# A change to a kernel

A Trainium2 kernel in raw Bass. Each change is traced through the code before it is run; then its result is given, and at the end why.

## The inputs

From the reference program:

~~~python
D_MODEL = 1024
BATCH = 1
SEQ = 512
DEPTH = 2
DEC_BATCH = 8
DEC_SEQ = 1
PAST_LEN = 256
PAGE_SIZE = 128
N_EVEN = (DEPTH + 1) // 2
N_ODD = DEPTH // 2
H_A = 4
DK_A = 64
DV_A = 2 * DK_A
Q_BLOCK = 128
H_B = 4
DK_B = 64
DV_B = 128
MLSTM_CHUNK = 128
GATE_CAP = 15.0
D_RNN = 1280
N_BLK = 5
BW = D_RNN // N_BLK
CONV_W = 4
LRU_C = 8.0
D_FF = -(-8 * D_MODEL // (3 * 256)) * 256
ALPHA = (2.0 * DEPTH) ** 0.25
BETA = (8.0 * DEPTH) ** -0.25
ALIBI_SLOPES = np.array([2.0 ** (-8.0 * (h + 1) / H_A) for h in range(H_A)], np.float32)
EVEN_SIZES = [H_A * 2 * DK_A, H_A * 2 * DK_A, H_A * DV_A, H_B * DK_B, H_B * DK_B, H_B * DV_B, H_B * DV_B, H_B, H_B]
EVEN_SPLITS = np.cumsum(EVEN_SIZES)[:-1].tolist()
P_EVEN = sum(EVEN_SIZES)
D_MIX_EVEN = H_A * DV_A + H_B * DV_B
kernel_name = "hybrid_diffattn_mlstm_rglru_decoder_step"
~~~

The reference program's inputs, by name, type and shape:

~~~text
x_prompt: float32 [1, 512, 1024]
x_sample: float32 [8, 1, 1024]
cache_k: float32 [1, 20, 128, 4, 2, 64]
cache_v: float32 [1, 20, 128, 4, 128]
state_C: float32 [1, 8, 4, 128, 64]
state_n: float32 [1, 8, 4, 64]
state_m: float32 [1, 8, 4]
state_h: float32 [1, 8, 1280]
state_conv: float32 [1, 8, 3, 1280]
page_table: int32 [8, 2]
c_prompt: float32 [1, 1024]
c_sample: float32 [8, 1024]
w_ada: float32 [2, 1024, 6144]
b_ada: float32 [2, 6144]
ln_g: float32 [2, 2, 1024]
ln_b: float32 [2, 2, 1024]
w_in_even: float32 [1, 1024, 3080]
w_out_even: float32 [1, 1024, 1024]
lam: float32 [1, 4, 64]
attn_norm_g: float32 [1, 128]
mlstm_norm_g: float32 [1, 4, 128]
b_i: float32 [1, 4]
b_f: float32 [1, 4]
w_in_odd: float32 [1, 1024, 2560]
w_out_odd: float32 [1, 1280, 1024]
conv_w: float32 [1, 4, 1280]
conv_b: float32 [1, 1280]
w_a: float32 [1, 5, 256, 256]
b_a: float32 [1, 1280]
w_x: float32 [1, 5, 256, 256]
b_x: float32 [1, 1280]
lru_lambda: float32 [1, 1280]
w_ffn_in: float32 [2, 1024, 5632]
w_ffn_out: float32 [2, 2816, 1024]
~~~

## The kernel

This version passes the check below. Parts that the changes do not touch are left out, as marked.

~~~python
from contextlib import ExitStack
import math
import numpy as np
import concourse.bass as bass
from concourse import mybir
F32 = mybir.dt.float32
F32R = mybir.dt.float32r
I32 = mybir.dt.int32
ACT = mybir.ActivationFunctionType
ALU = mybir.AluOpType
AX = mybir.AxisListType
P = 128
# ... lines 13 to 15 left out
NS = 8
HALF = 256
HS = NS // 2
HT = HALF + HS
H = 4
DK = 64
DV = 128
DR = 1280
KR = DR // P
# ... lines 25 to 28 left out
NPG = 2
NPOOL = 20
E_COLS = 3072
# ... lines 32 to 35 left out
NRAW, NSPLIT, NGRP = 4, 2, 4
SLOT = 2048
STEPS, ADA_EARLY = 18, 6
C_ID, C_MASK, C_DIST, C_SEL, C_COMB, C_SLOPE, C_DROW, C_ADA = 0, 128, 640, 1152, 2176, 2240, 2241, 2498
C_SELV = 2507
C_END = 2571
# ... lines 42 to 64 left out
def plan():
    st, use, order = {}, {}, []
    def one(*keys):
        for key in keys:
            use[key] = one.g
            one.g += 1
    one.g = 0
# ... lines 72 to 76 left out
        st[name] = s
# ... lines 78 to 97 left out
    for s in range(STEPS):
# ... lines 99 to 107 left out
        one(("mod", ADA_EARLY + s))
        if s < 15:
            one(("S", s + 1))
        if 1 <= s < 17:
            one(("T", s - 1))
        one(("sel", ADA_EARLY + s - 1))
# ... lines 114 to 121 stand in the diff
    one(("lnm", 0), ("lnq", 0))
    def ffn(l):
        for hf in range(2):
            stage(f"fi{l}{hf}", 11, 8, 256, 2)
            stage(f"fo{l}{hf}", 8, 11, 128, 1)
        one(("lnm", 2 * l + 1), ("lnq", 2 * l + 1))
# ... lines 128 to 137 left out
def trunk(nc, a, o):
    st, use, order = plan()
# ... lines 140 to 158 left out
    with ExitStack() as ctx:
        def sb(name, shape, dt=F32):
            return ctx.enter_context(nc.sbuf_tensor(name, shape, dt))
        def sem(name):
            return ctx.enter_context(nc.semaphore(name))
# ... lines 164 to 167 left out
        cn = sb("cn", [P, C_END])
# ... lines 169 to 173 left out
        OT = sb("OT", [P, KR, 40])
        sp8 = sb("sp8", [P, 4, KR])
        bT = sb("bT", [P, 101])
        gA = sb("gA", [P, 1])
        neglam = sb("neglam", [P, 1])
        ones = sb("ones", [P, P])
        onesD = sb("onesD", [P, P])
        epsc = sb("epsc", [P, 1])
        stmp = sb("stmp", [P, 2, HS])
# ... lines 183 to 189 stand in the diff
        ident = cn[:, C_ID:C_ID + P]
        base = (nc.sbuf_base + 31) // 32 * 32 if not callable(nc.sbuf_base) else None
        HTB = 2 * HT * 4
# ... lines 193 to 198 stand in the diff
        O_L = 40 * HTB
        accS, accQ = at("accS", [P, 2, HT], O_L), at("accQ", [P, 2, HT], O_L + HTB)
        sqb = [at(f"sqb{i}", [P, 2, HT], O_L + (2 + i) * HTB) for i in range(2)]
        mu, tv, rstd = (at(n, [P, 2, HT], O_L + (2 + i) * HTB) for i, n in enumerate(["mu", "tv", "rstd"]))
        db = [at(f"db{i}", [P, 2, HT], O_L + (5 + i) * HTB) for i in range(2)]
        nb = [at(f"nb{i}", [P, 2, HT], O_L + (7 + i) * HTB) for i in range(2)]
# ... lines 205 to 211 left out
        proj = at("proj", [P, 24, 2, HT], 0)
        O_M = O_U
        def am(name, shape, off, dt=F32):
            n = 4
            for x in shape[1:]:
                n *= x
            assert O_M + off + n <= O_L + 12 * HTB, name
# ... lines 219 to 237 stand in the diff
        ktok = am("ktok", [P, 4, 512], 20480)
        Sb = [at(f"Sb{i}", [P, 2, 512], 8 * HTB + i * 4096) for i in range(2)]
        Wb = [am(f"Wb{i}", [P, 512], 44960 + i * 2048) for i in range(2)]
# ... lines 241 to 265 stand in the diff
        gT = at("gT", [P, KR, 2, HT], 0)
        rT = at("rT", [P, KR, 2, HT], 10 * HTB)
        xr = at("xr", [P, KR, 3 + SEQ], 10 * HTB)
        XH, XL = at("XH", [P, KR, 2, HT], 20 * HTB, F32R), at("XL", [P, KR, 2, HT], 30 * HTB, F32R)
        aT, qT = at("aT", [P, KR, 2, HT], 20 * HTB), at("qT", [P, KR, 2, HT], 30 * HTB)
        YH, YL = at("YH", [P, KR, 2, HT], 20 * HTB, F32R), at("YL", [P, KR, 2, HT], 30 * HTB, F32R)
# ... lines 272 to 280 left out
        raw_loaded = [sem(f"raw_loaded{i}") for i in range(NRAW)]
        hi_done, lo_done = sem("hi_done"), sem("lo_done")
        filled = sem("psum_filled")
        freed = [sem(f"psum_freed{i}") for i in range(NGRP)]
        consts_loaded, x_loaded, small_loaded = sem("consts_loaded"), sem("x_loaded"), sem("small_loaded")
        memset_done = sem("memset_done")
        silu_c, c_hi, c_lo = sem("silu_c"), sem("c_hi"), sem("c_lo")
        dve_step, act_step, pool_step = sem("dve_step"), sem("act_step"), sem("pool_step")
        d_ready, n_ready, u_ready = sem("d_ready"), sem("n_ready"), sem("u_ready")
        uhi_ready, ulo_ready, x_ready = sem("uhi_ready"), sem("ulo_ready"), sem("x_ready")
        z_ready, sq_ready, acc_step = sem("z_ready"), sem("sq_ready"), sem("acc_step")
        mu_ready, var_ready, sd_ready = sem("mu_ready"), sem("var_ready"), sem("sd_ready")
        sil_ready, h_ready, hhi_ready, hlo_ready = sem("sil_ready"), sem("h_ready"), sem("hhi_ready"), sem("hlo_ready")
        evac = sem("proj_evacuated")
        act_q, dve_q = sem("act_answer"), sem("dve_ask")
        exq, pxq = sem("score_arg_ready"), sem("score_exp_ready")
        pt_ready, cm_ready = sem("pt_ready"), sem("cm_ready")
        for_pe = sem("dve_for_pe")
# ... lines 299 to 306 stand in the diff
        for_store = sem("dve_for_store")
        stored = sem("stored")
        rm_sq, rm_sd, rm_in, mix_hi, mix_lo = sem("rms_sq"), sem("rms_sd"), sem("rms_in"), sem("mix_hi"), sem("mix_lo")
        mx_ready = sem("mixed_ready")
        xr_ready, cv0, cv_ready, xch, xcl = sem("xr_ready"), sem("conv_first"), sem("conv_ready"), sem("xc_hi"), sem("xc_lo")
        i_ready, ix_ready, a_ready, q_ready, sqrt_ready = sem("i_ready"), sem("ix_ready"), sem("a_ready"), sem("q_ready"), sem("sqrt_ready")
        y_ready, yhi_ready, ylo_ready = sem("y_ready"), sem("yhi_ready"), sem("ylo_ready")
        y_stored, c_loaded, rsq_used, rr_ready = sem("y_stored"), sem("c_loaded"), sem("rsq_used"), sem("rr_ready")
        out_ready = sem("out_ready")
        zero_ready = sem("history_zero")
        block = ctx.enter_context(nc.Block())
        def ps(g):
            return psum[g % NGRP]
        def wait_filled(eng, g):
            eng.wait_ge(filled, g + 1)
        def free(ins, g):
            ins.then_inc(freed[g % NGRP], 1)
        def chain(eng, s):
            n = [0]
            def link(ins):
                n[0] += 1
                ins.then_inc(s, 1)
                eng.wait_ge(s, n[0])
            return link
        landed = {}
        def settled(eng, s, n=1):
            landed[s] = landed.get(s, 0) + n
            eng.wait_ge(s, landed[s])
        def tok(t):
            return t[:, :, 0:HALF]
        def smpl(t):
            return t[:, :, HALF:HT]
# ... lines 339 to 356 left out
                return a["w_in_odd"][0].rearrange("(k p) (c m) -> c p k m", p=P, m=256)
            if n in ("wa", "wx"):
                w = a["w_a" if n == "wa" else "w_x"][0].rearrange("n r m -> (n r) m")
                return w.rearrange("(k p) (c m) -> c p k m", p=P, m=P)
            return a["w_out_odd"][0].rearrange("(k p) (c m) -> c p k m", p=P, m=P)
# ... lines 362 to 369 stand in the diff
                if b >= 2:
                    sp.wait_ge(k_used, b - 1)
                for g in range(NPG):
                    pg = page(b, g)
# ... lines 374 to 390 stand in the diff
        @block.sync
        def _(sp):
            def load(s, c, it=None):
                gc = s.c0 + c
                slot = gc % NRAW
                if gc >= NRAW:
                    sp.wait_ge(lo_done, gc - NRAW + 1 + (0 if it is None else it * NRAW))
                v = weight_view(s)
                if s.name[:2] == "fi":
                    src = v[bass.ds(c + it * NRAW, 1)].rearrange("a p k g m -> (a p) k g m") if it is not None else v[c]
                    dst = raw[slot][:].rearrange("p (k g m) -> p k g m", k=8, g=2)
                    for g in range(2):
                        sp.dma_start(dst[:, :, g], src[:, :, g]).then_inc(raw_loaded[slot], 16)
                else:
                    src = v[bass.ds(c + it * NRAW, 1)].rearrange("a p k m -> (a p) k m") if it is not None else v[c]
                    dst = raw[slot][:, 0:s.k * s.m].rearrange("p (k m) -> p k m", m=s.m)
                    kh = s.k // 2
                    sp.dma_start(dst[:, 0:kh], src[:, 0:kh]).then_inc(raw_loaded[slot], 16)
                    sp.dma_start(dst[:, kh:], src[:, kh:]).then_inc(raw_loaded[slot], 16)
            sp.dma_start(cn[:], a["consts"]).then_inc(consts_loaded, 16)
            sp.dma_start(xtok[:], a["x_prompt"][0].rearrange("(b p) d -> p b d", p=P)).then_inc(x_loaded, 16)
            for s in order:
                if s.name == "gate":
                    gc = s.c0
                    sp.wait_ge(lo_done, gc - NRAW + 1)
                    dst = raw[gc % NRAW][:, 0:64].rearrange("p (k g m) -> p k g m", k=8, g=2)
                    src = a["w_in_even"][0][:, E_COLS:E_COLS + 8].rearrange("(k p) (g m) -> p k g m", p=P, g=2)
                    for g in range(2):
                        sp.dma_start(dst[:, :, g], src[:, :, g]).then_inc(raw_loaded[gc % NRAW], 16)
# ... lines 420 to 433 left out
            for tb in range(4):
                sp.wait_ge(out_ready, 3 + tb)
                sp.dma_start(o["y_prompt"][0][tb * P:(tb + 1) * P], ytok[tb][:]).then_inc(y_stored, 16)
            sp.wait_ge(out_ready, 7)
            sp.dma_start(o["y_sample"].rearrange("b t d -> (b t) d"), ysamp[0:NS]).then_inc(y_stored, 16)
            sp.wait_ge(y_stored, 16 * 5)
        @block.gpsimd
        def _(pool):
# ... lines 442 to 446 left out
            pool.memset(epsc[:], EPS).then_inc(memset_done, 1)
            settled(pool, memset_done)
            n = [0]
            def small(dst, src):
                pool.dma_start(dst, src).then_inc(small_loaded, 16)
# ... lines 452 to 469 left out
            def store(dst, src):
                pool.dma_start(dst, src).then_inc(stored, 16)
                stores[0] += 1
# ... lines 473 to 478 left out
            pool.wait_ge(for_store, 1)
            store(o["m_prompt"][0, 0].rearrange("(h e) -> h e", e=1), rowc[0:4, 1, SEQ - 1:SEQ])
            pool.wait_ge(stored, 16 * stores[0])
# ... lines 482 to 492 left out
            pool.wait_ge(for_store, 2)
            store(o["C_prompt"][0, 0].rearrange("h v k -> v h k"), Cst[:])
            store(o["n_prompt"][0].rearrange("a h k -> a (h k)"), nst[0:1].rearrange("p h k -> p (h k)"))
            pool.wait_ge(stored, 16 * stores[0])
            pool.wait_ge(for_store, 3)
            pool.memset(np8[:], 0.0).then_inc(region_p, 1)
# ... lines 499 to 510 stand in the diff
                if r == 0:
                    pool.wait_ge(stored, 16 * mid_stores)
                for t in range(KD):
                    pool.wait_ge(z_ready, 8 * r + t + 1)
                    k = 16 * r + 2 * t
# ... lines 516 to 529 left out
            def ln_center(r):
                pool.wait_ge(mu_ready, r + 1)
                for t in range(KD):
                    if t >= 2:
                        pool.wait_ge(n_ready, 8 * r + t - 1)
                    pool.tensor_tensor(db[t % 2][:], xT[:, t], mu[:], ALU.subtract).then_inc(d_ready, 1)
# ... lines 536 to 549 left out
            pool.wait_ge(stored, 16 * stores[0])
        def middle_act(act, link, hi):
            act.wait_ge(evac, 24)
            nc.scalar.activation(proj[:, 20:24], proj[:, 20:24], ACT.Sigmoid).then_inc(act_q, 1)
# ... lines 554 to 558 left out
            nc.scalar.activation(rows[0:4, 0], ps(g)[0:4, :, 0:HT], ACT.Tanh, scale=1.0 / 15.0,
                                 bias=sml[0:4, 8:9]).then_inc(act_q, 1)
# ... lines 561 to 565 left out
            nc.scalar.activation(rows[0:4, 2], rows[0:4, 2], ACT.Ln, bias=1.0).then_inc(act_q, 1)
# ... lines 567 to 582 left out
            def unit_exp(u):
                n = (u % 4 + 1) * P
                act.wait_ge(pb_ready, u + 1)
                for j in range(2):
                    ins = nc.scalar.activation(Sb[u % 2][:, j, 0:n], Sb[u % 2][:, j, 0:n], ACT.Exp,
                                               bias=st8[u % 2][:, j:j + 1], accum_out=st8[u % 2][:, 2 + j:3 + j])
                    ins.then_inc(smax_ready, 1)
                    settled(act, smax_ready)
            def head_rows(h):
# ... lines 592 to 594 left out
                if h >= 2:
                    act.wait_ge(for_pe, h + 2)
# ... lines 597 to 599 left out
            def head_state_weights(h):
                nc.scalar.activation(ncT[:], cmB[h % 2][:, 0, SEQ - 1:SEQ], ACT.Copy, scale=-1.0).then_inc(cm_ready, 1)
                settled(act, cm_ready)
                if h >= 1:
                    act.wait_ge(for_pe, h + 3)
                nc.scalar.activation(wl[:], acol[:, :, h], ACT.Exp, bias=ncT[:]).then_inc(cm_ready, 1)
                settled(act, cm_ready)
            def decay(k):
# ... lines 608 to 610 left out
                nc.scalar.activation(Ex[k % 2][:, 0:n], Ex[k % 2][:, 0:n], ACT.Exp, scale=-1.0,
                                     bias=acol[:, quarter, h:h + 1]).then_inc(pxq, 1)
# ... lines 613 to 621 left out
            act.wait_ge(for_store, 1)
            for s_ in range(STEPS):
# ... lines 624 to 627 left out
                    unit_exp(s_)
                    decay(s_)
                if s_ >= 1:
                    hi(ada.c0 + ADA_EARLY + s_ + 1)
                if 1 <= s_ < 17:
                    unit_wT(s_ - 1)
# ... lines 634 to 639 stand in the diff
            nc.scalar.activation(sm8[0:NS, 24:28], sm8[0:NS, 0:4], ACT.Exp, scale=-1.0).then_inc(act_q, 1)
            settled(act, act_q)
            act.wait_ge(dve_q, 6)
# ... lines 643 to 660 stand in the diff
                    act.wait_ge(freed[g % NGRP], g // NGRP + 1)
                else:
                    act.wait_ge(mx_ready, t - 3)
                nc.scalar.activation(MH[:, t], mxb[t % 2][:], ACT.Identity).then_inc(mix_hi, 1)
                settled(act, mix_hi)
        def cm_sem(ins):
# ... lines 667 to 670 left out
        def _(act):
            link = chain(act, act_step)
            def hi(c):
# ... lines 674 to 679 left out
                if s.name == "gate":
                    src = raw[c % NRAW][:, 0:64].rearrange("p (k g m) -> p k g m", k=8, g=2)
                    dst = whi[c % 2][:, 0:1024].rearrange("p (k g m) -> p k g m", k=8, m=32)[:, :, 0:2, 0:4]
# ... lines 683 to 700 left out
            nc.scalar.activation(cH[:, :, 0:9], ps(use["tc"])[:, 0, 0:72].rearrange("p (k c) -> p k c", c=9),
                                 ACT.Identity).then_inc(c_hi, 1)
# ... lines 703 to 712 left out
            nc.scalar.activation(sp8[:, 1], sp8[:, 1], ACT.Ln, bias=1.0).then_inc(act_q, 1)
            settled(act, act_q)
            def split_u(q):
                r = q - 1
                for t in range(KD):
                    if r >= 0:
                        act.wait_ge(n_ready, 8 * r + t + 1)
                        lt = lnT if r == 3 else lnA
                        nc.scalar.activation(xT[:, t], nb[t % 2][:], ACT.Identity, scale=lt[:, t, r:r + 1],
                                             bias=lt[:, t, 4 + r:5 + r]).then_inc(x_ready, 1)
                        settled(act, x_ready)
                    if q < 4:
                        act.wait_ge(u_ready, 8 * q + t + 1)
                        nc.scalar.activation(UH[:, t], ub[t % 2][:], ACT.Identity).then_inc(uhi_ready, 1)
                        settled(act, uhi_ready)
            def squares(r, t):
# ... lines 729 to 731 left out
                nc.scalar.activation(sqb[t % 2][:], xT[:, t], ACT.Square).then_inc(sq_ready, 1)
                settled(act, sq_ready)
            def ln_sqrt(r):
                act.wait_ge(var_ready, r + 1)
                nc.scalar.activation(tv[:], tv[:], ACT.Sqrt).then_inc(sd_ready, 1)
                settled(act, sd_ready)
            def ffn(l):
                for hf in range(2):
                    s = st[f"fi{l}{hf}"]
                    for c in range(s.n):
# ... lines 742 to 751 left out
                        if l == 1 and hf == 0 and c == 0:
                            act.wait_ge(stored, 16 * count["rows_stored"])
                        nc.scalar.activation(HH[:, c], hb[c % 2][:], ACT.Identity).then_inc(hhi_ready, 1)
# ... lines 755 to 758 left out
                        if hf == 1 and c >= 1:
                            squares(2 * l + 1, c - 1)
                squares(2 * l + 1, KD - 1)
                ln_sqrt(2 * l + 1)
            split_u(0)
            for c in range(12):
# ... lines 765 to 770 stand in the diff
                    squares(0, 2 * c - 2)
                    squares(0, 2 * c - 1)
            squares(0, 6)
            squares(0, 7)
            ln_sqrt(0)
# ... lines 776 to 779 left out
            for c in range(s.n):
                hi(s.c0 + c + 2)
                for m in range(2):
# ... lines 783 to 788 left out
                    else:
                        t -= KR
                        act.wait_ge(xr_ready, t + 1)
                        nc.scalar.activation(tok(xc[:, t]), xr[:, t, 0:SEQ].rearrange("p (a b) -> p a b", a=2),
                                             ACT.Identity, scale=OT[:, t, 32:33],
                                             bias=OT[:, t, 36:37]).then_inc(cv0, 1)
                        settled(act, cv0)
            for t in range(KR):
                act.wait_ge(cv_ready, 1)
                nc.scalar.activation(XH[:, t], xc[:, t], ACT.Identity).then_inc(xch, 1)
                settled(act, xch)
            for w, col in (("wa", 37), ("wx", 38)):
                s = st[w]
                for c in range(2):
                    for b in range(5):
# ... lines 804 to 806 left out
                        if w == "wa":
                            if g == s.g0:
                                act.wait_ge(for_store, 8)
# ... lines 810 to 820 left out
            act.wait_ge(xcl, KR)
            act.wait_ge(ix_ready, KR)
            act.wait_ge(freed[(st["wx"].g0 + 9) % NGRP], (st["wx"].g0 + 9) // NGRP + 1)
            for t in range(KR):
# ... lines 825 to 828 left out
                nc.scalar.activation(isb[t % 2][:], aT[:, t], ACT.Square).then_inc(a_ready, 1)
                settled(act, a_ready)
            for t in range(KR):
                act.wait_ge(q_ready, t + 1)
                nc.scalar.activation(qT[:, t], qT[:, t], ACT.Sqrt).then_inc(sqrt_ready, 1)
                settled(act, sqrt_ready)
            for t in range(KR):
                act.wait_ge(y_ready, t + 1)
                nc.scalar.activation(YH[:, t], ysb[t % 2][:], ACT.Identity).then_inc(yhi_ready, 1)
# ... lines 838 to 848 left out
        def middle_dve(dve, link, lo, modulation_rows, select, modulation_sums):
            v = nc.vector
            v.tensor_copy(smp[:, 0:20].rearrange("p t (a b) -> p t a b", a=2), proj[:, 0:20, :, HALF:HT]).then_inc(for_pe, 1)
            settled(dve, for_pe)
            v.tensor_scalar(sml[0:4, 8:9], bgi[0:4, 0:1], 1.0 / 15.0, None, ALU.mult).then_inc(dve_q, 1)
# ... lines 854 to 879 left out
            v.tensor_copy(rows[0:4, 5, 0, 8:16].rearrange("p (a b) -> p a b", a=2), smpl(x_f)).then_inc(for_pe, 1)
# ... lines 881 to 895 left out
            v.memset(sml[:, 10:11], 0.0).then_inc(for_store, 1)
# ... lines 897 to 936 left out
            def state_keys(h):
# ... lines 938 to 940 left out
                v.tensor_tensor(kw[:], bkv[:, :, 512 + h * DK:512 + (h + 1) * DK],
                                wl[:].unsqueeze(2).broadcast_to([P, 4, DK]), ALU.mult).then_inc(pt_ready, 1)
                settled(dve, pt_ready)
            def head_end(h):
# ... lines 945 to 958 left out
                v.memset(sml[:, 10:11], 0.0).then_inc(for_pe, 1)
# ... lines 960 to 981 left out
            v.memset(sml[:, 10:11], 0.0).then_inc(for_store, 1)
            settled(dve, for_store)
            v.memset(sml[:, 10:11], 0.0).then_inc(region_q, 1)
            settled(dve, region_q)
            v.memset(sml[:, 10:11], 0.0).then_inc(for_store, 1)
# ... lines 987 to 989 left out
            for i, key in enumerate(("stokA", "stokB")):
                g = use[key]
                wait_filled(dve, g)
                free(v.tensor_copy(stok[0:NS, i * 1024:(i + 1) * 1024], ps(g)[0:NS].rearrange("p a b -> p (a b)")), g)
                dve.wait_ge(freed[g % NGRP], g // NGRP + 1)
# ... lines 995 to 1016 stand in the diff
            link(v.tensor_reduce(sm8[0:NS, 44:48], np8[0:NS, 256:512].rearrange("p (r d) -> p r d", d=DK), AX.X, ALU.add))
            sel8 = cn[0:NS, C_SEL:C_SEL + 1024].rearrange("p (b m) -> p b m", b=8)
            link(v.tensor_tensor(s8[0:NS, 0:64].rearrange("p (b r) -> p b r", b=8), sel8[:, :, 0:8],
                                 sm8[0:NS, 40:48].unsqueeze(1).broadcast_to([NS, 8, 8]), ALU.mult))
# ... lines 1021 to 1026 stand in the diff
            link(v.tensor_tensor(sm8[0:NS, 16:20], ig, sm8[0:NS, 0:4], ALU.subtract))
            v.tensor_tensor(sm8[0:NS, 20:24], sm8[0:NS, 4:8], sm8[0:NS, 0:4], ALU.subtract).then_inc(dve_q, 1)
            settled(dve, dve_q)
            q_, k_ = stok[0:NS, 1536:1792], stok[0:NS, 1792:2048]
            link(v.tensor_tensor(np8[0:NS, 256:512], q_, k_, ALU.mult))
            link(v.tensor_reduce(sm8[0:NS, 28:32], np8[0:NS, 256:512].rearrange("p (h k) -> p h k", h=H), AX.X, ALU.add))
# ... lines 1033 to 1052 left out
            v.memset(sml[:, 10:11], 0.0).then_inc(for_store, 1)
            settled(dve, for_store)
            v.memset(sml[:, 10:11], 0.0).then_inc(for_pe, 1)
# ... lines 1056 to 1064 left out
            v.tensor_scalar(t32[0:64, 0, 0:1], t32[0:64, 0, 2:3], -1.0, None, ALU.mult).then_inc(dve_q, 1)
# ... lines 1066 to 1068 left out
            v.tensor_scalar(Pq[0:64], Pq[0:64], t32[0:64, 0, 3:4], None, ALU.mult).then_inc(for_pe, 1)
# ... lines 1070 to 1072 left out
            v.tensor_copy(wTs[:], ps(g)[:, 0, 0:96].rearrange("p (a b) -> p a b", a=3)).then_inc(for_pe, 1)
            settled(dve, for_pe)
            dve.wait_ge(for_pe, 11)
            free(v.tensor_copy(sml[0:1, 11:12], ps(g)[0:1, 0, 0:1]), g)
            dve.wait_ge(freed[g % NGRP], g // NGRP + 1)
            def hb_view(x):
# ... lines 1079 to 1084 stand in the diff
                                 t32[:, 0].rearrange("p (h b) -> p h b", h=H), ALU.add))
            free(v.tensor_copy(sml[0:1, 11:12], ps(g)[0:1, 0, 0:1]), g)
            dve.wait_ge(freed[g % NGRP], g // NGRP + 1)
            link(v.tensor_copy(proj[:, 0:4, :, HALF:HT], t32[:, 1].rearrange("p (h a b) -> p h a b", h=H, a=2)))
            g = use["pk"]
            wait_filled(dve, g)
# ... lines 1091 to 1093 left out
            bv = smp[:, 16:20].rearrange("p h b -> p b h")
            tt = t32[:].rearrange("p a (b h) -> p a b h", h=H)
            link(v.tensor_tensor(tt[:, 0], bv, pks[:, :, 8:12], ALU.mult))
            link(v.tensor_tensor(tt[:, 1], CqS[:], pks[:, :, 12:16], ALU.mult))
            link(v.tensor_tensor(tt[:, 0], tt[:, 0], tt[:, 1], ALU.add))
            for hf in range(2):
# ... lines 1100 to 1118 stand in the diff
                v.tensor_tensor(ML[:, t], mxb[t % 2][:], MH[:, t].bitcast(F32), ALU.subtract).then_inc(mix_lo, 1)
                settled(dve, mix_lo)
            for t in range(8):
                g = use[("rb", t)]
                wait_filled(dve, g)
                src = proj[:, t] if t < 4 else proj[:, 12 + t]
# ... lines 1125 to 1127 left out
                if t >= 4:
                    v.tensor_tensor(mxb[t % 2][:], mxb[t % 2][:], proj[:, 16 + t], ALU.mult).then_inc(mx_ready, 1)
# ... lines 1130 to 1134 left out
        def _(dve):
            link = chain(dve, dve_step)
            v = nc.vector
            def lo(c):
# ... lines 1139 to 1142 left out
                if s.name == "gate":
                    src = raw[c % NRAW][:, 0:64].rearrange("p (k g m) -> p k g m", k=8, g=2)
# ... lines 1145 to 1161 left out
            v.memset(sml[:, 1:2], 0.0).then_inc(c_lo, 1)
# ... lines 1163 to 1171 left out
            def setup_dve():
# ... lines 1173 to 1207 left out
                v.tensor_scalar(lamr[0:1, 261:262], lamr[0:1, 260:261], -LAM_INIT, None, ALU.add).then_inc(for_pe, 1)
# ... lines 1209 to 1249 left out
            def make_u(q):
                r = q - 1
                def low(t):
                    dve.wait_ge(uhi_ready, 8 * q + t + 1)
                    v.tensor_tensor(UL[:, t], ub[t % 2][:], UH[:, t].bitcast(F32), ALU.subtract).then_inc(ulo_ready, 1)
# ... lines 1255 to 1448 left out
            v.tensor_copy(xsm[:].rearrange("p k (a b) -> p k a b", a=2), xT[:, :, :, HALF:HT]).then_inc(for_pe, 1)
            settled(dve, for_pe)
            for tb in range(4):
# ... lines 1452 to 1456 left out
                v.memset(sml[:, 7:8], 0.0).then_inc(out_ready, 1)
# ... lines 1458 to 1462 left out
        def middle_pe(pe, begin, done, mod_products, mod_select):
# ... lines 1464 to 1488 left out
            pe.wait_ge(for_pe, 3)
# ... lines 1490 to 1498 left out
            def head_rows(h):
                g = use[("bc", h)]
                begin(g)
                sel = cn[0:4, C_SEL + h * P:C_SEL + (h + 1) * P]
# ... lines 1503 to 1584 left out
            mod_select(ada, 23)
            pe.wait_ge(for_store, 3)
            for key, tiles in (("stokA", list(range(8))), ("stokB", [8, 9, 10, 11, 12, 13, 14, 15])):
                g = use[key]
                begin(g)
                for i, t in enumerate(tiles):
# ... lines 1591 to 1602 stand in the diff
            for pg in range(NPG):
                T.transpose(ps(g)[0:64, 0, pg * P:(pg + 1) * P], Sc[:, pg], ident)
            done(T.matmul(ps(g)[0:64, 1, 0:1], s8[0:NS, 0:64], ones[0:NS, 0:1], start=True, stop=True))
            g = use["wT"]
            begin(g)
            pe.wait_ge(for_pe, 10)
            for pg in range(NPG):
                T.matmul(ps(g)[:, 0, pg * 32:(pg + 1) * 32], Pq[0:64, pg * P:(pg + 1) * P], Comb[0:64], start=True, stop=True)
            done(T.matmul(ps(g)[:, 0, 64:96], Pq[0:64, 256:257].broadcast_to([64, P]), Comb[0:64], start=True, stop=True))
            g = use["pvs"]
# ... lines 1613 to 1626 stand in the diff
            pe.wait_ge(for_pe, 9)
            for b in range(NS):
# ... lines 1629 to 1651 stand in the diff
            T = nc.tensor
            def begin(g, it=None, per=0):
                if g >= NGRP:
                    pe.wait_ge(freed[g % NGRP], g // NGRP if it is None else g // NGRP + it * per)
            def done(ins):
                ins.then_inc(filled, 1)
            def products(s, c, xh, xl, it=None):
                gc = s.c0 + c
                pe.wait_ge(lo_done, gc + 1 if it is None else gc + 1 + it * NRAW)
# ... lines 1661 to 1711 left out
            def setup_pe():
# ... lines 1713 to 1726 left out
                pe.wait_ge(for_pe, 1)
                done(T.matmul(ps(use["lam"])[:, 0, 0:1], ones[0:1, :], lamr[0:1, 261:262], start=True, stop=True))
            def mod_products(s, c, it=None):
                gc = s.c0 + c
                pe.wait_ge(lo_done, gc + 1 if it is None else gc + 1 + it * NRAW)
# ... lines 1732 to 1738 left out
            def mod_select(s, c, it=None):
# ... lines 1740 to 1742 left out
                pe.wait_ge(freed[gm % NGRP], gm // NGRP + 1 if it is None else gm // NGRP + 1 + it * 2)
# ... lines 1744 to 1779 left out
            pe.wait_ge(xcl, KR)
# ... lines 1781 to 1831 left out
    arrays, ins = {}, {}
# ... lines 1833 to 1835 left out
        ins[name] = nc.dram_tensor(f"in_{name}", arr.shape, mybir.dt.from_np(arr.dtype), kind="ExternalInput").ap()
# ... lines 1837 to 1840 left out
~~~

## The check

Each version is built for the chip and then run in the instruction-level simulator with its race detector on. The run must end, and the outputs must be finite and agree with the reference within bounds. A version can fail by a data race, a semaphore race, a deadlock, NaN or inf, wrong values, a read of memory that it has not written, or a refusal by the build. The simulator fills memory that was never written with NaN and refuses most reads of bytes that still belong to an earlier tile.

## Change 1, to the kernel above

~~~diff
--- before.py
+++ after.py
@@ -114,8 +114,7 @@
     one(("sel", 23), "stokA", "stokB")
     for b in range(NS):
         one(("qb", b))
-    one("st", "wT", "pvs", "pk")
-    one("rms")
+    one("rms", "st", "wT", "pvs", "pk", "rmsS")
     for t in range(8):
         one(("rb", t))
     stage("eout", 4, 8, 256, 2)
@@ -183,7 +182,6 @@
         sml = sb("sml", [P, 64])
         psig = sb("psig", [P, 1])
         xrS = sb("xrS", [P, KR, NS])
-        tS = sb("tS", [P, 2, KR, NS])
         pgt = sb("pgt", [P, 16], I32)
         mpv = sb("mpv", [P, H])
         bgi = sb("bgi", [P, 2])
@@ -193,6 +191,9 @@
         cH = nc.alloc_sbuf_tensor_at("cH", [P, KD, 18], F32R, offset=base)
         OS = nc.alloc_sbuf_tensor_at("OS", [P, KR, 20], F32, offset=base)
         base += KR * 20 * 4
+        smp = nc.alloc_sbuf_tensor_at("smp", [P, 20, NS], F32, offset=base)
+        tS = nc.alloc_sbuf_tensor_at("tS", [P, 2, KR, NS], F32, offset=base)
+        base += 20 * NS * 4
         def at(name, shape, off, dt=F32):
             return nc.alloc_sbuf_tensor_at(name, shape, dt, offset=base + off)
         O_U = 24 * HTB
@@ -219,19 +220,18 @@
             return at(name, shape, O_M + off, dt)
         vtok = am("vtok", [P, 4, 512], 0)
         bkv = am("bkv", [P, 4, 768], 8192)
-        stok = am("stok", [P, 2048], 20480)
-        smp = am("smp", [P, 24, NS], 28672)
+        stok = am("stok", [P, 2048], 8192)
         rowc = am("rowc", [P, 2, SEQ], 29440)
         acol = am("acol", [P, 4, H], 33536)
         gst = sml[:, 16:24]
         ncT = am("ncT", [P, 1], 33632)
         wl = am("wl", [P, 4], 33664)
         kw = am("kw", [P, 4, DK], 33696)
-        Cst = am("Cst", [P, H, DK], 34720)
-        nst = am("nst", [P, H, DK], 35744)
+        Cst = am("Cst", [P, H, DK], 53152)
+        nst = am("nst", [P, H, DK], 54176)
         cmB = [am(f"cmB{i}", [P, 2, 512], 36768 + i * 4096) for i in range(2)]
         PTall = am("PT", [P, 1280], 20480)
-        Ex = [am("Ex0", [P, 512], 25600), am("Ex1", [P, 512], 53152)]
+        Ex = [am("Ex0", [P, 512], 25600), am("Ex1", [P, 512], 34720)]
         pt_off = [0, 512, 896, 1152]
         PT = [PTall[:, pt_off[i]:pt_off[i] + 512 - i * P] for i in range(4)]
         rows = am("rows", [P, 6, 2, HT], 36768)
@@ -241,25 +241,33 @@
         wTb = [am(f"wTb{i}", [P, 512], 49056 + i * 2048) for i in range(2)]
         st8 = [am(f"st8{i}", [P, 8], 55200 + i * 32) for i in range(2)]
         modrow = am("modrow", [P, 2, 256], 56192)
+        rsq = [at(f"rsq{i}", [P, 2, HT], (4 + i) * HTB) for i in range(2)]
+        selr = at("selr", [P, NS * P], 6 * HTB + 4 * 4096, F32R)
         Kp = [am(f"Kp{i}", [P, NPG, 512], i * 4096) for i in range(2)]
-        Vp = [am(f"Vp{i}", [P, NPG, 512], 8192 + i * 4096) for i in range(3)]
-        kbc = am("kbc", [P, NS, 256], 29440)
-        prod = am("prod", [P, NPG, 512], 37632)
-        Sc = am("Sc", [P, NPG, 64], 41728)
-        Pq = am("Pq", [P, 257], 42240)
-        s8 = am("s8", [P, 64], 43296)
-        CqS = am("CqS", [P, NS, H], 44320)
-        wTs = am("wTs", [P, 3, 32], 44448)
-        pks = am("pks", [P, NS, 16], 44832)
-        Comb = am("Comb", [P, 32], 45344)
-        sm8 = am("sm8", [P, 96], 45472)
-        np8 = am("np8", [P, 512], 45856)
-        t32 = am("t32", [P, 2, 32], 44064)
-        Cs = am("Cs", [P, NS, 256], 47968)
+        stoks = am("stok_split", [P, 2, 1024], 16384, F32R)
+        Vp = [at(f"Vp{i}", [P, NPG, 512], 6 * HTB + i * 4096) for i in range(4)]
+        Vp += [am(f"Vp{4 + i}", [P, NPG, 512], i * 4096) for i in range(2)]
+        Vp += [am(f"Vp{6 + i}", [P, NPG, 512], 16384 + i * 4096) for i in range(2)]
+        qbc = am("qbc", [P, NS, 256], 24576)
+        rmb = [am(f"rmb{i}", [P, 2, HT], 24576 + i * HTB) for i in range(2)]
+        kbc = am("kbc", [P, NS, 256], 33280)
+        Cs = am("Cs", [P, NS, 256], 41472)
+        O_S = 49664
+        Sc = am("Sc", [P, NPG, 64], O_S)
+        Pq = am("Pq", [P, 257], O_S + 512)
+        s8 = am("s8", [P, 64], O_S + 1568)
+        CqS = am("CqS", [P, NS, H], O_S + 1824)
+        wTs = am("wTs", [P, 3, 32], O_S + 1952)
+        pks = am("pks", [P, NS, 16], O_S + 2336)
+        Comb = am("Comb", [P, 32], O_S + 2848)
+        sm8 = am("sm8", [P, 96], O_S + 2976)
+        np8 = am("np8", [P, 512], O_S + 3360)
+        t32 = am("t32", [P, 2, 32], O_S + 5408)
+        cfac = am("cfac", [P, 2, 32], O_S + 5664)
+        rsS = am("rsS", [P, 8, 2, HS], O_S + 5920)
         MH, ML = at("MH", [P, 8, 2, HT], O_U, F32R), at("ML", [P, 8, 2, HT], O_U + 8 * HTB, F32R)
-        rmb = [at(f"rmb{i}", [P, 2, HT], O_L + (4 + i) * HTB) for i in range(2)]
-        rsq = [at(f"rsq{i}", [P, 2, HT], O_L + (6 + i) * HTB) for i in range(2)]
-        mxb = [at(f"mxb{i}", [P, 2, HT], O_L + (8 + i) * HTB) for i in range(2)]
+        rrh, rrl = at("rrh", [P, 2, HT], 6 * HTB, F32R), at("rrl", [P, 2, HT], 7 * HTB, F32R)
+        mxb = [at(f"mxb{i}", [P, 2, HT], (8 + i) * HTB) for i in range(2)]
         HH, HL = at("HH", [P, KH, 2, HT], 0, F32R), at("HL", [P, KH, 2, HT], 11 * HTB, F32R)
         silb = [at(f"silb{i}", [P, 2, HT], O_L + (5 + i) * HTB) for i in range(2)]
         hb = [at(f"hb{i}", [P, 2, HT], O_L + (7 + i) * HTB) for i in range(2)]
@@ -299,8 +307,10 @@
         pb_ready, w_ready = sem("p_ready"), sem("w_ready")
         smax_ready = sem("smax_ready")
         past_k = [sem(f"past_k{i}") for i in range(2)]
-        past_v = [sem(f"past_v{i}") for i in range(3)]
-        k_used, v_used = sem("past_k_used"), sem("past_v_used")
+        past_v = [sem(f"past_v{i}") for i in range(NS)]
+        k_used = sem("past_k_used")
+        tok_hi, tok_lo, kq_ready, cq_ready = sem("tokens_hi"), sem("tokens_lo"), sem("kq_ready"), sem("cq_ready")
+        rr_hi, tokens_stored = sem("rr_hi"), sem("tokens_stored")
         state_loaded, region_q = sem("state_loaded"), sem("region_free")
         state_n_loaded = sem("state_n_loaded")
         region_p = sem("prompt_states_stored")
@@ -362,8 +372,6 @@
         def past(sp):
             sp.wait_ge(small_loaded, 16 * N_SMALL)
             sp.wait_ge(region_q, 1)
-            sp.dma_start(Cs[:], a["state_C"][0].rearrange("b h v k -> v (b h) k")).then_inc(state_loaded, 16)
-            pages = [None] * 16
             def page(b, g):
                 return sp.value_load(pgt[0:1, 2 * b + g:2 * b + g + 1], min_val=0, max_val=NPOOL - 1)
             def load_k(b):
@@ -374,17 +382,20 @@
                     src = a["cache_k"][0][bass.ds(pg, 1)].rearrange("a p h j d -> (a p) (h j d)")
                     sp.dma_start(Kp[b % 2][:, g], src).then_inc(past_k[b % 2], 16)
             def load_v(b):
-                if b >= 3:
-                    sp.wait_ge(v_used, b - 2)
+                if b >= 4:
+                    sp.wait_ge(k_used, 7 if b == 4 else 8)
                 for g in range(NPG):
                     pg = page(b, g)
                     src = a["cache_v"][0][bass.ds(pg, 1)].rearrange("a p h d -> (a p) (h d)")
-                    sp.dma_start(Vp[b % 3][:, g], src).then_inc(past_v[b % 3], 16)
-            for b in range(NS):
+                    sp.dma_start(Vp[b][:, g], src).then_inc(past_v[b], 16)
+            load_k(0)
+            load_k(1)
+            sp.dma_start(Cs[:], a["state_C"][0].rearrange("b h v k -> v (b h) k")).then_inc(state_loaded, 16)
+            for b in range(2, NS):
                 load_k(b)
-                if b < 3:
-                    load_v(b)
-            for b in range(3, NS):
+                if b < 6:
+                    load_v(b - 2)
+            for b in range(4, NS):
                 load_v(b)
         N_SMALL = 15
         count = {}
@@ -499,12 +510,23 @@
             settled(pool, region_p)
             pool.dma_start(np8[0:NS, 0:256], a["state_n"][0].rearrange("b h k -> b (h k)")).then_inc(state_n_loaded, 16)
             pool.wait_ge(for_store, 5)
-            store(o["k_sample"][0].rearrange("b t h j d -> (b t) (h j d)"), stok[0:NS, 512:1024])
-            store(o["v_sample"][0].rearrange("b t h d -> (b t) (h d)"), stok[0:NS, 1024:1536])
+            pool.dma_start(o["k_sample"][0].rearrange("b t h j d -> (b t) (h j d)"), stok[0:NS, 512:1024]).then_inc(tokens_stored, 16)
+            pool.dma_start(o["v_sample"][0].rearrange("b t h d -> (b t) (h d)"), stok[0:NS, 1024:1536]).then_inc(tokens_stored, 16)
+            pool.wait_ge(state_loaded, 16)
+            for b in range(NS):
+                pool.wait_ge(kq_ready, 2 * b + 1)
+                pool.tensor_tensor(qbc[:, b], qbc[:, b], Cs[:, b], ALU.mult).then_inc(cq_ready, 1)
+                settled(pool, cq_ready)
             pool.wait_ge(for_store, 6)
             store(o["m_sample"][0], sm8[0:NS, 0:4])
             store(o["n_sample"][0].rearrange("b h k -> b (h k)"), np8[0:NS, 256:512])
             pool.wait_ge(for_store, 7)
+            C4 = Cs[:].rearrange("p b (h k) -> p (b h) k", h=H)
+            K4 = kbc[:].rearrange("p b (h k) -> p (b h) k", h=H)
+            pool.wait_ge(kq_ready, 2 * NS)
+            link(pool.tensor_tensor(K4, K4, cfac[:, 0].unsqueeze(2).broadcast_to([P, 32, DK]), ALU.mult))
+            link(pool.tensor_tensor(C4, C4, cfac[:, 1].unsqueeze(2).broadcast_to([P, 32, DK]), ALU.mult))
+            link(pool.tensor_tensor(C4, C4, K4, ALU.add))
             store(o["C_sample"][0].rearrange("b h v k -> v (b h) k"), Cs[:].rearrange("p b (h k) -> p (b h) k", h=H))
             mid_stores = count["middle"] = stores[0]
             def ln_sums(r):
@@ -634,6 +656,24 @@
                 if s_ < 16 and quarter == 0:
                     head_state_weights(h)
             hi(ada.c0 + ada.n + 1)
+            act.wait_ge(for_store, 5)
+            nc.scalar.activation(stoks[0:NS, 0].rearrange("p (a c) -> p a c", a=2),
+                                 stok[0:NS].rearrange("p (a c) -> p a c", c=512)[:, 0:4:3], ACT.Identity).then_inc(tok_hi, 1)
+            settled(act, tok_hi)
+            nc.scalar.activation(selr[0:NS], cn[0:NS, C_SEL:C_SEL + NS * P], ACT.Identity).then_inc(tok_hi, 1)
+            settled(act, tok_hi)
+            for b in range(NS):
+                g = use[("qb", b)]
+                wait_filled(act, g)
+                for i, dst in enumerate((qbc, kbc)):
+                    nc.scalar.activation(dst[:, b], ps(g)[:, 1, i * 256:(i + 1) * 256], ACT.Identity).then_inc(kq_ready, 1)
+                    settled(act, kq_ready)
+            for t in range(8):
+                src = proj[:, t] if t < 4 else proj[:, 12 + t]
+                if t >= 2:
+                    act.wait_ge(rsq_used, t - 1)
+                nc.scalar.activation(tok(rsq[t % 2]), tok(src), ACT.Square).then_inc(rm_sq, 1)
+                settled(act, rm_sq)
             act.wait_ge(dve_q, 5)
             nc.scalar.activation(sm8[0:NS, 16:24], sm8[0:NS, 16:24], ACT.Exp).then_inc(act_q, 1)
             settled(act, act_q)
@@ -643,18 +683,22 @@
             nc.scalar.activation(Pq[0:64], Pq[0:64], ACT.Exp, bias=t32[0:64, 0, 0:1],
                                  accum_out=t32[0:64, 0, 1:2]).then_inc(act_q, 1)
             settled(act, act_q)
-            act.wait_ge(for_pe, 12)
-            act.wait_ge(stored, 16 * count["middle"])
-            for t in range(8):
-                src = proj[:, t] if t < 4 else proj[:, 12 + t]
-                if t >= 2:
-                    act.wait_ge(rsq_used, t - 1)
-                nc.scalar.activation(rsq[t % 2][:], src, ACT.Square).then_inc(rm_sq, 1)
-                settled(act, rm_sq)
             g = use["rms"]
             wait_filled(act, g)
-            free(nc.scalar.activation(rmb[0][0:8], ps(g)[0:8, :, 0:HT], ACT.Sqrt, bias=epsc[0:8]), g)
+            free(nc.scalar.activation(tok(rmb[0][0:8]), ps(g)[0:8, :, 0:HALF], ACT.Sqrt, bias=epsc[0:8]), g)
             act.wait_ge(freed[g % NGRP], g // NGRP + 1)
+            act.wait_ge(for_pe, 12)
+            nc.scalar.activation(rsS[:, 0:4], proj[:, 0:4, :, HALF:HT], ACT.Square)
+            nc.scalar.activation(rsS[:, 4:8], proj[:, 16:20, :, HALF:HT], ACT.Square).then_inc(rm_sq, 1)
+            settled(act, rm_sq)
+            g = use["rmsS"]
+            wait_filled(act, g)
+            free(nc.scalar.activation(smpl(rmb[0][0:8]), ps(g)[0:8, :, 0:HS], ACT.Sqrt, bias=epsc[0:8]), g)
+            act.wait_ge(freed[g % NGRP], g // NGRP + 1)
+            act.wait_ge(rr_ready, 1)
+            nc.scalar.activation(rrh[0:8], rmb[1][0:8], ACT.Identity).then_inc(rr_hi, 1)
+            settled(act, rr_hi)
+            act.wait_ge(tokens_stored, 32)
             for t in range(8):
                 g = use[("rb", t)]
                 if t < 4:
@@ -765,6 +809,7 @@
                 hi(st["ein"].c0 + c + 2)
             hi(st["gate"].c0 + 2)
             middle_act(act, link, hi)
+            act.wait_ge(stored, 16 * count["middle"])
             for c in range(4):
                 hi(st["eout"].c0 + c + 2)
                 if c >= 1:
@@ -995,22 +1040,23 @@
                 v.memset(sml[:, 10:11], 0.0).then_inc(for_store, 1)
                 settled(dve, for_store)
             modulation_sums(1)
-            dve.wait_ge(region_p, 1)
-            dve.wait_ge(state_loaded, 16)
-            dve.wait_ge(state_n_loaded, 16)
+            dve.wait_ge(tok_hi, 2)
+            v.tensor_tensor(stoks[0:NS, 1].rearrange("p (a c) -> p a c", a=2),
+                            stok[0:NS].rearrange("p (a c) -> p a c", c=512)[:, 0:4:3],
+                            stoks[0:NS, 0].bitcast(F32).rearrange("p (a c) -> p a c", a=2), ALU.subtract).then_inc(tok_lo, 1)
+            settled(dve, tok_lo)
             for b in range(NS):
                 g = use[("qb", b)]
                 wait_filled(dve, g)
                 dve.wait_ge(past_k[b % 2], 32 * (b // 2 + 1))
-                link(v.tensor_tensor(prod[:], Kp[b % 2][:], ps(g)[:, 0:1, :].broadcast_to([P, NPG, 512]), ALU.mult))
-                v.tensor_reduce(Sc[:, :, b * 8:(b + 1) * 8], prod[:].rearrange("p g (r d) -> p g r d", d=DK), AX.X,
+                dve.wait_ge(kq_ready, 2 * b + 2)
+                free(v.tensor_tensor(Kp[b % 2][:], Kp[b % 2][:], ps(g)[:, 0:1, :].broadcast_to([P, NPG, 512]), ALU.mult), g)
+                dve.wait_ge(freed[g % NGRP], g // NGRP + 1)
+                v.tensor_reduce(Sc[:, :, b * 8:(b + 1) * 8], Kp[b % 2][:].rearrange("p g (r d) -> p g r d", d=DK), AX.X,
                                 ALU.add).then_inc(k_used, 1)
                 settled(dve, k_used)
-                dve.wait_ge(k_used, b + 1)
-                link(v.tensor_tensor(prod[:, 0, 0:256], Cs[:, b], ps(g)[:, 1, 0:256], ALU.mult))
-                link(v.tensor_reduce(CqS[:, b], prod[:, 0, 0:256].rearrange("p (h k) -> p h k", h=H), AX.X, ALU.add))
-                free(v.tensor_copy(kbc[:, b], ps(g)[:, 1, 256:512]), g)
-                dve.wait_ge(freed[g % NGRP], g // NGRP + 1)
+            dve.wait_ge(region_p, 1)
+            dve.wait_ge(state_n_loaded, 16)
             link(v.tensor_tensor(np8[0:NS, 256:512], stok[0:NS, 0:256], stok[0:NS, 512:768], ALU.mult))
             link(v.tensor_reduce(sm8[0:NS, 40:44], np8[0:NS, 256:512].rearrange("p (r d) -> p r d", d=DK), AX.X, ALU.add))
             link(v.tensor_tensor(np8[0:NS, 256:512], stok[0:NS, 256:512], stok[0:NS, 768:1024], ALU.mult))
@@ -1021,6 +1067,8 @@
             v.scalar_tensor_tensor(Comb[0:64], cn[0:64, C_COMB + 32:C_COMB + 64], neglam[0:64, 0:1],
                                    cn[0:64, C_COMB:C_COMB + 32], ALU.mult, ALU.add).then_inc(for_pe, 1)
             settled(dve, for_pe)
+            dve.wait_ge(cq_ready, NS)
+            link(v.tensor_reduce(CqS[:], qbc[:].rearrange("p b (h k) -> p b h k", h=H), AX.X, ALU.add))
             ig, lf = gst[0:NS, 0:4], gst[0:NS, 4:8]
             link(v.tensor_tensor(sm8[0:NS, 4:8], lf, mpv[0:NS], ALU.add))
             link(v.tensor_tensor(sm8[0:NS, 0:4], sm8[0:NS, 4:8], ig, ALU.max))
@@ -1079,6 +1127,9 @@
                 return x.rearrange("p (b h) -> p h b", h=H)
             vnew = smp[:, 8:12]
             link(v.tensor_tensor(t32[:, 0].rearrange("p (h b) -> p h b", h=H), vnew, hb_view(wTs[:, 2]), ALU.mult))
+            g = use["rms"]
+            dve.wait_ge(freed[g % NGRP], g // NGRP + 1)
+            link(v.reciprocal(tok(rmb[1][0:8]), tok(rmb[0][0:8])))
             g = use["pvs"]
             wait_filled(dve, g)
             link(v.tensor_tensor(t32[:, 1].rearrange("p (h b) -> p h b", h=H), hb_view(ps(g)[:, 0, 0:32]),
@@ -1100,19 +1151,15 @@
                 link(v.tensor_copy(proj[:, 16:20, hf, HALF:HT], tt[:, 0, hf * HS:(hf + 1) * HS].rearrange("p b h -> p h b")))
             v.memset(sml[:, 10:11], 0.0).then_inc(for_pe, 1)
             settled(dve, for_pe)
-            link(v.tensor_tensor(tt[:, 0], bv, pks[:, :, 4:8], ALU.mult))
-            C4 = Cs[:].rearrange("p b (h k) -> p (b h) k", h=H)
-            K4 = kbc[:].rearrange("p b (h k) -> p (b h) k", h=H)
-            bck = lambda x: x.unsqueeze(2).broadcast_to([P, 32, DK])
-            link(v.tensor_tensor(K4, K4, bck(t32[:, 0]), ALU.mult))
-            link(v.tensor_copy(t32[:, 1].rearrange("p (b h) -> p b h", h=H), pks[:, :, 0:4]))
-            link(v.tensor_tensor(C4, C4, bck(t32[:, 1]), ALU.mult))
-            link(v.tensor_tensor(C4, C4, K4, ALU.add))
-            v.memset(sml[:, 10:11], 0.0).then_inc(for_store, 1)
+            link(v.tensor_tensor(cfac[:, 0].rearrange("p (b h) -> p b h", h=H), bv, pks[:, :, 4:8], ALU.mult))
+            v.tensor_copy(cfac[:, 1].rearrange("p (b h) -> p b h", h=H), pks[:, :, 0:4]).then_inc(for_store, 1)
             settled(dve, for_store)
-            g = use["rms"]
+            g = use["rmsS"]
             dve.wait_ge(freed[g % NGRP], g // NGRP + 1)
-            v.reciprocal(rmb[1][0:8], rmb[0][0:8]).then_inc(rr_ready, 1)
+            v.reciprocal(smpl(rmb[1][0:8]), smpl(rmb[0][0:8])).then_inc(rr_ready, 1)
+            settled(dve, rr_ready)
+            dve.wait_ge(rr_hi, 1)
+            v.tensor_tensor(rrl[0:8], rmb[1][0:8], rrh[0:8].bitcast(F32), ALU.subtract).then_inc(rr_ready, 1)
             settled(dve, rr_ready)
             def low_mixed(t):
                 dve.wait_ge(mix_hi, t + 1)
@@ -1591,12 +1638,25 @@
                     ins = T.transpose(ps(g)[0:NS, i // 4, (i % 4) * P:(i % 4 + 1) * P], smp[:, t], ident)
                 done(ins)
             pe.wait_ge(for_store, 5)
+            pe.wait_ge(tok_lo, 1)
             for b in range(NS):
                 g = use[("qb", b)]
                 begin(g)
-                sel = cn[0:NS, C_SEL + b * P:C_SEL + (b + 1) * P]
-                T.matmul(ps(g)[:, 0], sel, stok[0:NS, 0:512], start=True, stop=True)
-                done(T.matmul(ps(g)[:, 1], sel, stok[0:NS, 1536:2048], start=True, stop=True))
+                for j in range(2):
+                    for i in range(2):
+                        ins = T.matmul(ps(g)[:, j], selr[0:NS, b * P:(b + 1) * P], stoks[0:NS, i, j * 512:(j + 1) * 512],
+                                       start=(i == 0), stop=(i == 1))
+                done(ins)
+            g = use["rms"]
+            begin(g)
+            for t in range(8):
+                pe.wait_ge(rm_sq, t + 1)
+                for hf in range(2):
+                    ins = T.matmul(ps(g)[0:8, hf, 0:HALF], cn[:, C_SELV + 8 * t:C_SELV + 8 * t + 8], rsq[t % 2][:, hf, 0:HALF],
+                                   start=(t == 0), stop=(t == 7))
+                if t < 7:
+                    ins.then_inc(rsq_used, 1)
+            done(ins)
             g = use["st"]
             begin(g)
             pe.wait_ge(for_pe, 8)
@@ -1613,14 +1673,12 @@
             begin(g)
             pe.wait_ge(for_pe, 11)
             for b in range(NS):
-                pe.wait_ge(past_v[b % 3], 32 * (b // 3 + 1))
+                pe.wait_ge(past_v[b], 32)
                 for h in range(H):
                     for pg in range(NPG):
                         col = 4 * b + h
-                        ins = T.matmul(ps(g)[:, 0, col:col + 1], Vp[b % 3][:, pg, h * DV:(h + 1) * DV], wTs[:, pg, col:col + 1],
+                        ins = T.matmul(ps(g)[:, 0, col:col + 1], Vp[b][:, pg, h * DV:(h + 1) * DV], wTs[:, pg, col:col + 1],
                                        start=(pg == 0), stop=(pg == NPG - 1))
-                if b < NS - 1:
-                    ins.then_inc(v_used, 1)
             done(ins)
             g = use["pk"]
             begin(g)
@@ -1629,23 +1687,22 @@
                 ins = T.matmul(ps(g)[:, 0, 16 * b:16 * b + 16], cn[0:NS, C_SEL + b * P:C_SEL + (b + 1) * P], sm8[0:NS, 64:80],
                                start=True, stop=True)
             done(ins)
-            g = use["rms"]
+            g = use["rmsS"]
             begin(g)
+            pe.wait_ge(rm_sq, 9)
             for t in range(8):
-                pe.wait_ge(rm_sq, t + 1)
                 for hf in range(2):
-                    ins = T.matmul(ps(g)[0:8, hf, 0:HT], cn[:, C_SELV + 8 * t:C_SELV + 8 * t + 8], rsq[t % 2][:, hf],
+                    ins = T.matmul(ps(g)[0:8, hf, 0:HS], cn[:, C_SELV + 8 * t:C_SELV + 8 * t + 8], rsS[:, t, hf],
                                    start=(t == 0), stop=(t == 7))
-                if t < 7:
-                    ins.then_inc(rsq_used, 1)
             done(ins)
-            pe.wait_ge(rr_ready, 1)
+            pe.wait_ge(rr_ready, 2)
             for t in range(8):
                 g = use[("rb", t)]
                 begin(g)
                 for hf in range(2):
-                    ins = T.matmul(ps(g)[:, hf, 0:HT], cn[0:8, C_SEL + t * P:C_SEL + (t + 1) * P], rmb[1][0:8, hf],
-                                   start=True, stop=True)
+                    for r in (rrh, rrl):
+                        ins = T.matmul(ps(g)[:, hf, 0:HT], selr[0:8, t * P:(t + 1) * P], r[0:8, hf],
+                                       start=(r is rrh), stop=(r is rrl))
                 done(ins)
         @block.tensor
         def _(pe):
~~~

### Trace

1. Hunks in diff order.
- plan: "rms" moves ahead of "st"; "rmsS" is added after "pk", so later PSUM indices shift by one.
- tS leaves `sb`; smp (now 20 tiles) and tS share 640 bytes above OS.
- am layout: stok to 8192, Cst/nst to 53152/54176, Ex1 to 34720.
- New or moved: rsq, selr, stoks, eight Vp, qbc, rmb, kbc, Cs, the O_S block, cfac, rsS, rrh/rrl, mxb; prod goes.
- Semaphores: past_v times eight, tok_hi, tok_lo, kq_ready, cq_ready, rr_hi, tokens_stored; v_used goes.
- sync: load order and V gating.
- gpsimd: token stores, q*C products, C update.
- ACT: token split, qb copies, rms in two parts, rrh; the `stored` wait moves before eout.
- DVE: tok_lo, in-place K product, later region_p wait, CqS in one reduce, split reciprocal, rrl.
- PE: F32R qb and rb, rms early, rmsS.

2. Bytes. HT = 260 and HTB = 2080, so O_M = 49920 and O_L is am 33280. The am assert allows 28*2080 = 58240. O_S = 49664: Sc to 50176, Pq 50176 to 51204, s8 51232 to 51488, CqS to 51616, wTs to 52000, pks to 52512, Comb to 52640, sm8 to 53024, np8 to 55072, t32 to 55328, cfac to 55584, rsS to 55840. modrow starts at 56192. No overlap inside the block, and the assert holds. smp and tS are both 640 bytes; OS takes 800 and cH 576, so base is clear. tS's removal balances that growth.

3. The moved prompt buffers. Ex1 takes 34720 to 36768, between the end of kw (33696+1024 = 34720) and rows/cmB at 36768. Cst and nst take 53152 to 55200, between wTb1's end (53152) and st8 (55200). They overlap np8 and the first 128 bytes of t32. Can np8 be written while Cst is being stored? Pool stores Cst and nst, does `pool.wait_ge(stored, 16 * stores[0])`, then memsets np8 and raises region_p. DVE waits for region_p before its first np8 and t32 writes. Closed.

4. The region_p wait now comes after the qb loop. What is written sooner? ACT writes qbc (24576 to 32768) and kbc (33280 to 41472) after for_store 5. rowc is 29440 to 33536, and `rowc[0:4, 1, SEQ - 1:SEQ]` sits at 33532, inside kbc[:,0]. Its store is issued after for_store 1 and Pool waits for it before lines 482 to 492. Does ACT learn of that completion? The printed for_store 5 chain (DVE copying stok) contains no pool wait; any dependence of the 18 steps on pool work lies in those left-out lines. The store is issued many steps earlier, but time is not order. This stays an open risk rather than a proven race.

5. region_q and the DMA targets. DVE raises it after the head work, before stok. Vp[0..3] cover absolute 12480 to 28864 (proj 6 to 13, and Sb); Cs covers cmB1, Wb and the first 608 bytes of wTb0; Kp covers vtok. All are read by head and unit steps that precede it in the printed sequence. stok over bkv is written later by DVE itself. selr covers 28864 to 32960, below proj 16 at 33280, so the live outputs and gates are untouched. rsq covers proj 4 and 5, which are dead keys.

6. V loads. `load_v(b)` for b = 0..3 needs no slot. b = 4 uses Kp[0]'s bytes, last read for token 6, and waits for k_used 7. b = 5 uses Kp[1] and waits for 8. b = 6, 7 use stoks (16384 to 24576); k_used 8 follows DVE's `wait_filled` on qb 7, so PE has read stoks. Each past_v[b] receives 2*16 = 32 once. Sync order: load_k(7) waits for k_used 6, before any wait for 7. No cycle.

7. Tokens. `[:, 0:4:3]` on four blocks of 512 picks 0 and 3, columns 0:512 and 1536:2048, as the old matmuls took. ACT writes hi and then selr (tok_hi 2); DVE waits for 2 and writes lo; PE waits for tok_lo 1. Two F32R matmuls per bank, start on the first and stop on the second, leave hi+lo. Bank 1 halves go to qbc and kbc: columns 0:256 and 256:512, as before.

8. qb loop, b = 0: ACT raises kq_ready to 1 then 2; DVE waits for 2, multiplies Kp[0] and frees the group. b = 3: DVE waits for 8 and past_k[1] at 64. b = 7: 16 and past_k[1] at 128. ACT and DVE reads of one group are ordered, so no bank is shared in time. Each group is freed once. Pool at b waits for 2b+1, which is the qbc increment; it raises cq_ready to 8, and DVE waits for NS before reducing.

9. Can the early rms deadlock? Number qb0 as 0: rms 8, st 9, wT 10, pvs 11, pk 12, rmsS 13, rb0 14. rms needs qb4 freed by DVE, which needs only kq_ready and K loads. ACT squares come after all copies; t >= 2 waits for rsq_used t-1, raised by PE per tile. pk needs rms freed; ACT frees it after the Pq exponential, which depends on st, already issued. rmsS needs st freed, rb3 needs rmsS freed. Closed.

10. rmb lies in qbc. ACT's first rmb write follows dve_q waits that come after the linked CqS reduce and thus the last qbc read. rmb also lies under ML, but rmb[1]'s last reads are rrh (rr_hi) and rrl (rr_ready 2), both before ML. PE now reads rrh/rrl at proj 6 and 7; they overwrite Vp0 and 64 bytes of Vp1 after pvs is filled. mxb at 8 and 9 likewise.

11. rsS: the first activation has no increment; the second raises rm_sq to 9, and PE waits for 9 before reading both halves. Could tiles 0 to 3 be stale? The Trainium skill says ScalarE's queue is strict FIFO, but does not spell out that one instruction's completion increment covers its predecessor for another engine's read. The two writes are disjoint, so nothing clashes on ACT. A modest risk of a reported race remains.

12. MH ends at am 16640 and ML at 33280, exactly where kbc starts, so pool's C update may overlap rb work. ACT writes MH over stok only after `act.wait_ge(tokens_stored, 32)`. The region at O_L is reused by squares after the moved `stored` wait, and by ln_sums(0) after mid_stores. mid_stores excludes the two token stores, which have their own count.

13. Pool C update: for_store 7 now comes with cfac[:,1], cfac[:,0] having been linked before; kq_ready 16 covers kbc. Three chained ops in SBUF, no PSUM operand, then the store. The pool `link` is among left-out lines, though pool_step exists. C = C*f + K*(v*i) matches the removed DVE lines.

14. Weighing: counts, slots and groups close. The riskiest new access is ACT's early kbc write over rowc's last column, ordered only through left-out pool lines; next comes the first rsS write without its own increment. Neither is shown to fail, and the values agree, so a pass is forecast; a data race is the main alternative.

Verdict before the run: it passes the check (chance of passing: 70 in 100).

### Result

The version passed the check.

## Why change 1 passed

A near version read memory that it had not written, or went out of bounds:

~~~text
RuntimeError: Attempt to read data for sbuf tensor Cst_84 (id: 72) accessed memory that's potentially conflicting with
  - wTb1_98 (line 198, 
~~~

From that version to this one:

~~~diff
--- before.py
+++ after.py
@@ -228,6 +228,6 @@
         wl = am("wl", [P, 4], 33664)
         kw = am("kw", [P, 4, DK], 33696)
-        Cst = am("Cst", [P, H, DK], 53024)
-        nst = am("nst", [P, H, DK], 54048)
+        Cst = am("Cst", [P, H, DK], 53152)
+        nst = am("nst", [P, H, DK], 54176)
         cmB = [am(f"cmB{i}", [P, 2, 512], 36768 + i * 4096) for i in range(2)]
         PTall = am("PT", [P, 1280], 20480)
@@ -311,5 +311,5 @@
         k_used = sem("past_k_used")
         tok_hi, tok_lo, kq_ready, cq_ready = sem("tokens_hi"), sem("tokens_lo"), sem("kq_ready"), sem("cq_ready")
-        rr_hi = sem("rr_hi")
+        rr_hi, tokens_stored = sem("rr_hi"), sem("tokens_stored")
         state_loaded, region_q = sem("state_loaded"), sem("region_free")
         state_n_loaded = sem("state_n_loaded")
@@ -511,6 +511,6 @@
             pool.dma_start(np8[0:NS, 0:256], a["state_n"][0].rearrange("b h k -> b (h k)")).then_inc(state_n_loaded, 16)
             pool.wait_ge(for_store, 5)
-            store(o["k_sample"][0].rearrange("b t h j d -> (b t) (h j d)"), stok[0:NS, 512:1024])
-            store(o["v_sample"][0].rearrange("b t h d -> (b t) (h d)"), stok[0:NS, 1024:1536])
+            pool.dma_start(o["k_sample"][0].rearrange("b t h j d -> (b t) (h j d)"), stok[0:NS, 512:1024]).then_inc(tokens_stored, 16)
+            pool.dma_start(o["v_sample"][0].rearrange("b t h d -> (b t) (h d)"), stok[0:NS, 1024:1536]).then_inc(tokens_stored, 16)
             pool.wait_ge(state_loaded, 16)
             for b in range(NS):
@@ -699,4 +699,5 @@
             nc.scalar.activation(rrh[0:8], rmb[1][0:8], ACT.Identity).then_inc(rr_hi, 1)
             settled(act, rr_hi)
+            act.wait_ge(tokens_stored, 32)
             for t in range(8):
                 g = use[("rb", t)]
~~~

The tightest place is the new home of the prompt state. `wTb` gives `wTb1` the start 49056 + 2048 = 51104 and 2048 bytes, so it ends at 53152. `Cst` and `nst` each take 4 × 64 × 4 = 1024 bytes. At 53152 and 54176 they end at 54176 and 55200, exactly where `st8` begins. `Ex1`, which held 53152 to 55200, moved to 34720, the place that `Cst` and `nst` left.

In the near version `Cst` began at 53024, so its first 128 bytes were the last 128 of `wTb1`. The message names that pair: a read of `Cst` met bytes potentially conflicting with `wTb1`. The instruction that read is not named. Likely a wT write for a later unit fell on a state kept across heads.

The rule comes from the check and the message: the simulator refuses most reads of bytes that still belong to another tile, and it refused this read of `Cst`. The assert in `am` bounds the end of a buffer and compares no neighbours. `np8` and `t32` also share bytes with the states, but later: Pool waits for the stores before `pool.memset(np8[:], 0.0).then_inc(region_p, 1)`, and DVE waits for `region_p`. The kernel before the change kept `Cst` at 34720, clear of `wTb1`; the version that passed here starts it at 53152, where `wTb1` ends.

The trace in hindsight. The forecast was right. Step 3 decided it: it placed `Cst` and `nst` "between wTb1's end (53152) and st8 (55200)" and closed the later np8 and t32 overlap by `region_p`. Step 14 nevertheless ranked rowc under `kbc` as the riskiest access and did not name this edge.

Step 5 is false in "Cs covers cmB1": cmB1 runs 40864 to 44960 and Cs starts at 41472, so Cs covers 3488 of 4096 bytes; the first 608 lie under `kbc`.

Step 4 rested on left-out Pool and step lines, step 11 on completion order that was not spelled out. For this run the race detector reported neither; that settles nothing about the chip.

To carry over. When buffers with hand-written offsets are moved next to others, compute the end in bytes of each neighbour that is live at the same time: here 51104 + 2048 must not exceed the start of `Cst`, and the assert in `am` does not test that.
